# A change to a kernel

A Trainium2 kernel in Tile. Each change is traced through the code before it is run; then its result is given, and at the end why.

## The inputs

From the reference program:

~~~python
D_MODEL = 1024
BATCH = 1
SEQ = 1024
DEPTH = 1
CHUNK = 64
LEFT_CHUNKS = 8
BAND = (LEFT_CHUNKS + 1) * CHUNK
ATT_HEADS = 8
ATT_HEAD_DIM = 64
ATT_WIDTH = ATT_HEADS * ATT_HEAD_DIM
MAX_REL = 128
LRU_WIDTH = D_MODEL
LRU_BLOCKS = 16
LRU_BLOCK = LRU_WIDTH // LRU_BLOCKS
CONV_WIDTH = 4
LRU_C = 8.0
D_FF = 2816
N_SUB = 3
EPS = 1e-6
PROJ_SIZES = (ATT_WIDTH, ATT_WIDTH, ATT_WIDTH, LRU_WIDTH, LRU_WIDTH, D_MODEL, D_MODEL)
PROJ_WIDTH = sum(PROJ_SIZES)
kernel_name = "hybrid_chunked_attn_rglru_macaron_block"
_drawn_inputs = setup_inputs
def setup_inputs(seed: int = 0) -> dict:
    key = jax.random.key(seed)
    ks = jax.random.split(key, 24)
    L, D, F, W = DEPTH, D_MODEL, D_FF, LRU_WIDTH
    nrm = lambda k, shape, fan_in: jax.random.normal(k, shape, jnp.float32) * (fan_in ** -0.5)
    u = jax.random.uniform(ks[20], (L, W), jnp.float32, 0.9, 0.999)
    p = u ** (1.0 / LRU_C)
    lam = jnp.log(p) - jnp.log1p(-p)
    return {
        "x": jax.random.normal(ks[0], (BATCH, SEQ, D), jnp.float32),
        "c": jax.random.normal(ks[1], (BATCH, D), jnp.float32),
        "w_ada": nrm(ks[2], (L, D, N_SUB * 3 * D), D) * 0.5,
        "b_ada": 0.02 * jax.random.normal(ks[3], (L, N_SUB * 3 * D), jnp.float32),
        "norm_pre": 1.0 + 0.05 * jax.random.normal(ks[4], (L, N_SUB, D), jnp.float32),
        "norm_post": 1.0 + 0.05 * jax.random.normal(ks[5], (L, N_SUB, D), jnp.float32),
        "ffn1_w_gu": nrm(ks[6], (L, D, 2 * F), D),
        "ffn1_w_down": nrm(ks[7], (L, F, D), F),
        "w_in": nrm(ks[8], (L, D, PROJ_WIDTH), D),
        "rel_bias": 0.5 * jax.random.normal(ks[9], (L, ATT_HEADS, 2 * MAX_REL + 1), jnp.float32),
        "conv_w": nrm(ks[10], (L, CONV_WIDTH, W), CONV_WIDTH),
        "conv_b": 0.02 * jax.random.normal(ks[11], (L, W), jnp.float32),
        "lru_wa": nrm(ks[12], (L, LRU_BLOCKS, LRU_BLOCK, LRU_BLOCK), LRU_BLOCK),
        "lru_ba": 0.02 * jax.random.normal(ks[13], (L, W), jnp.float32),
        "lru_wx": nrm(ks[14], (L, LRU_BLOCKS, LRU_BLOCK, LRU_BLOCK), LRU_BLOCK),
        "lru_bx": 0.02 * jax.random.normal(ks[15], (L, W), jnp.float32),
        "lru_lambda": lam,
        "w_att_o": nrm(ks[16], (L, ATT_WIDTH, D), ATT_WIDTH),
        "w_rec_o": nrm(ks[17], (L, W, D), W),
        "w_out": nrm(ks[18], (L, D, D), D),
        "ffn2_w_gu": nrm(ks[19], (L, D, 2 * F), D),
        "ffn2_w_down": nrm(ks[21], (L, F, D), F),
    }
def setup_inputs(seed=0):
    import zlib
    import numpy as np
    out = dict(_drawn_inputs(seed))
    spreads = {}
    factors = {'norm_post': 3.156, 'rel_bias': 3.193, 'conv_b': 3.043, 'lru_ba': 26.935, 'lru_bx': 8.0}
    for name, (base, spread) in spreads.items():
        noise = np.random.default_rng([zlib.crc32(name.encode()), seed]).standard_normal(out[name].shape)
        drawn = base * np.exp(spread * noise) if base else spread * noise
        out[name] = __import__('jax').numpy.asarray(drawn.astype(out[name].dtype))
    for name, factor in factors.items():
        out[name] = (out[name] * factor).astype(out[name].dtype)
    return out
~~~

## The kernel

This version passes the check below. Parts that the changes do not touch are left out, as marked.

~~~python
from contextlib import ExitStack
from functools import partial
from types import SimpleNamespace
import concourse.bass as bass
import concourse.tile as tile
from concourse import mybir
from concourse.masks import make_identity
from concourse._compat import with_exitstack
F32 = mybir.dt.float32
F32R = mybir.dt.float32r
BF16 = mybir.dt.bfloat16
AF = mybir.ActivationFunctionType
ALU = mybir.AluOpType
PE_ENGINE = mybir.EngineType.PE
CORE_ENGINES = {PE_ENGINE, mybir.EngineType.DVE, mybir.EngineType.Activation, mybir.EngineType.Pool}
ALL_ENGINES = {
    mybir.EngineType.PE, mybir.EngineType.DVE, mybir.EngineType.Activation, mybir.EngineType.Pool, mybir.EngineType.SP
}
PSUM = bass.MemoryType.PSUM
DRAM = bass.MemoryType.DRAM
P = 128
S = 1024
D = 1024
KB = D // P
SB = S // P
DFF = 2816
NF = DFF // P
HEADS = 8
HD = 64
AW = 512
EPS = 1e-6
# ... lines 32 to 38 stand in the diff
GATES = (2, 0, 2, 4)
NORM_ACT = ()
DIRECT = {0: 4, 2: 3}
KEPT_FROM = 5
FIRST_HALF = (((0, 1), (), ()), ((2, 3), (0,), ()), ((), (1, 2), ()), ((), (3,), (0, 1)), ((), (), (2, 3)))
@with_exitstack
def kernel_body(
    ctx: ExitStack,
    tc: tile.TileContext,
    x, c, w_ada, b_ada, norm_pre, norm_post, ffn1_w_gu, ffn1_w_down, w_in, rel_rows,
    conv_w, conv_b, lru_wa, lru_ba, lru_wx, lru_bx, lru_lambda, w_att_o, w_rec_o,
    w_out, ffn2_w_gu, ffn2_w_down, out,
    upto: int = 3,
):
    nc = tc.nc
    x = x[0]
    out = out[0]
    w_ada = w_ada[0]
    w_in = w_in[0]
    cpool = ctx.enter_context(tc.tile_pool(name="cpool", bufs=1))
    hpool = ctx.enter_context(tc.tile_pool(name="hpool", bufs=16))
    wpool = ctx.enter_context(tc.tile_pool(name="wpool", bufs=4))
    pool = ctx.enter_context(tc.tile_pool(name="pool", bufs=1))
    dpool = ctx.enter_context(tc.tile_pool(name="dpool", bufs=1, space=DRAM))
    cnt = [0]
    tmp = [None]
    def nm(s):
        cnt[0] += 1
        return f"{s}_{cnt[0]}"
    def t4(name, dtype=F32, shape=(P, 1024)):
        return pool.tile(list(shape), dtype, tag="t4", bufs=22, name=nm(name))
    def tu(name, dtype=F32, shape=(P, 1024)):
        return tmp[0].tile(list(shape), dtype, tag="u", bufs=3, name=nm(name))
    def tv(name, shape=(P, 512)):
        return tmp[0].tile(list(shape), F32, tag="v", bufs=2, name=nm(name))
    def small(name, n=1):
        return cpool.tile([P, n], F32, tag=f"small{n}", bufs=12 if n == 1 else 2, name=nm(name))
    ident = cpool.tile([P, P], F32, name="ident")
    make_identity(nc, ident)
    ones_r = cpool.tile([P, P], F32R, name="ones_r")
    nc.vector.tensor_scalar(ones_r, ident, 0.0, 1.0, op0=ALU.mult, op1=ALU.add)
    ones = ones_r.bitcast(F32)
    nhalf = cpool.tile([P, 1], F32, name="nhalf")
    nc.vector.memset(nhalf, -0.5)
    ps = [None]
    nbank = [6]
    def bank(name):
        return ps[0].tile([P, 512], F32, tag="ps", bufs=nbank[0], name=nm(name))
# ... lines 87 to 90 left out
        return ps[0].tile([P, 512], F32, tag="tr", bufs=2, name=nm(name))
    colsA = cpool.tile([P, 104], F32, name="colsA")
    colsB = cpool.tile([P, 64], F32, name="colsB")
    def load_columns():
        rowsC = tu("rowsC", shape=(P, P))
        nc.scalar.dma_start(rowsC[0:8, :], c.rearrange("o (k p) -> (o k) p", p=P))
        rowsA = tu("rowsA", shape=(P, P))
# ... lines 98 to 109 left out
    def load_columns_b():
        rowsB = tu("rowsB", shape=(P, P))
# ... lines 112 to 121 left out
    def split(raw, hi, lo, eng=None):
        nc.scalar.copy(hi, raw)
        (eng or nc.vector).tensor_tensor(lo, raw, hi.bitcast(F32), op=ALU.subtract)
    def prep(src, shape, eng=None, spare=False):
        raw = wpool.tile(shape, F32, tag="raw", bufs=3, name=nm("raw"))
        nc.sync.dma_start(raw, src)
        if spare:
            hi, lo = t4("wh", F32R, shape), t4("wl", F32R, shape)
# ... lines 130 to 156 left out
    BANK = "needs a bank"
    def ada_acc(v, alloc):
        acc = alloc("acc")
        for k in range(KB):
            if raw_home[0] == "t4":
                raw = t4("rawa")
            elif raw_home[0] == "u":
                raw = tu("rawa")
            else:
                raw = wpool.tile([P, 1024], F32, tag="raw", bufs=3, name=nm("rawa"))
# ... lines 167 to 176 left out
    def ada_cols(v):
        acc = None
        for acc in ada_acc(v, tu):
# ... lines 180 to 187 left out
        sub, kind = divmod(v, 3)
        badd = colsA[:, 8 + v * 8 : 16 + v * 8]
        if kind == 0:
            nc.vector.tensor_tensor(scol[sub], pc[:, 0:KB], badd, op=ALU.add)
        else:
            sc = small("adat", KB)
            nc.vector.tensor_tensor(sc, pc[:, 0:KB], badd, op=ALU.add)
            nc.vector.scalar_tensor_tensor(
                acol[sub], sc, 1.0, colsA[:, 80 + sub * 8 : 88 + sub * 8], op0=ALU.add, op1=ALU.mult
# ... lines 197 to 200 left out
    class FirstModulation:
        def __init__(self, j0, n, per):
            self.j0, self.n, self.per, self.tiles = j0, n, per, []
        def load(self, q0=0, q1=None):
            width = self.n * P
            for q in range(q0, KB // self.per if q1 is None else q1):
                t = t4("rawa", shape=(P, self.per, 2, width))
# ... lines 208 to 239 left out
    gate_d = {sub: dpool.tile([P, D], F32, name=f"gate{sub}") for sub in (1, 2)}
    def load_gate(sub):
        gtile[sub] = tmp[0].tile([P, D], F32, tag="gate", bufs=1, name=nm("gate"))
        nc.sync.dma_start(gtile[sub], gate_d[sub])
    def ada_gate(sub, res_w, alloc=tu):
        v = sub * 3 + 2
# ... lines 246 to 250 left out
        gtile[sub] = g
        bb = tu("bb")
        nc.sync.dma_start(bb, brow(b_ada[0, v * D : (v + 1) * D]))
        for h in range(2):
            sl = slice(h * 512, (h + 1) * 512)
            ah, al = (tmp[0].tile([P, 512], F32R, tag="junk", bufs=2, name=nm("acch")) for _ in range(2))
            split(acc[:, sl], ah, al)
            yield BANK
            pg = trbank("pg")
            nc.tensor.matmul(pg, ones_r, ah, start=True, stop=False)
            nc.tensor.matmul(pg, ones_r, al, start=False, stop=True)
            nc.vector.tensor_tensor(g[:, sl], pg, bb[:, sl], op=ALU.add)
        bb2 = tu("bb2")
        nc.sync.dma_start(bb2, brow(norm_post[0, sub]))
        nc.vector.scalar_tensor_tensor(g, g, res_w, bb2, op0=ALU.mult, op1=ALU.mult)
        if sub in gate_d:
            nc.sync.dma_start(gate_d[sub], g)
        yield
    bgq = []
    at = [None]
    def bg(n=1, banks=True):
        for _ in range(n):
            while bgq and (banks or at[0] is not BANK):
                try:
                    at[0] = next(bgq[0])
                    break
                except StopIteration:
                    at[0] = None
                    bgq.pop(0)
    def bg_flush():
        while bgq:
            bg()
    def rstd_of(src, eps):
        junk = tmp[0].tile([P, D], BF16, tag="junk", bufs=2, name=nm("junk"))
        r = small("rstd")
        nc.scalar.activation(junk, src, AF.Square, scale=D ** -0.5, accum_out=r)
        nc.gpsimd.tensor_scalar(r, r, eps, None, op0=ALU.add)
        nc.gpsimd.tensor_tensor(r, r, nhalf, op=ALU.pow)
        return r
    def new_h():
        hh = [hpool.tile([P, S], F32R, tag="h", bufs=16, name=nm("hh")) for _ in range(KB)]
        hl = [hpool.tile([P, S], F32R, tag="h", bufs=16, name=nm("hl")) for _ in range(KB)]
        return hh, hl
    def lo_h(sh, k, h32, hh, hl, eng=None):
        sl = slice(sh * 512, (sh + 1) * 512)
        (eng or nc.vector).tensor_tensor(hl[k][:, sl], h32, hh[k][:, sl].bitcast(F32), op=ALU.subtract)
    whole_h = {}
    def evac_h(sub, sh, k, pt, hh, hl, on_act, with_lo=True, eng=None):
# ... lines 299 to 305 stand in the diff
            h32 = tv("h32")
        if on_act:
            nc.scalar.activation(h32, pt, AF.Identity, bias=sf, scale=sc)
        else:
            nc.vector.tensor_scalar(h32, pt, sc, sf, op0=ALU.mult, op1=ALU.add)
        if with_lo:
            lo_h(sh, k, h32, hh, hl, eng)
        return h32
    def make_h(sub, sh, xhs, hh, hl, ks=range(KB), on_act=(1, 0), eng=None):
        for k in ks:
            pt = trbank("pt")
            for i in range(4):
                nc.tensor.transpose(pt[:, i * P : (i + 1) * P], xhs[i][:, k * P : (k + 1) * P], ident)
            evac_h(sub, sh, k, pt, hh, hl, on_act[k % 2], eng=eng)
    class Epilogue:
        def __init__(self, sub, xin, xout, eps, make):
            self.sub, self.xin, self.xout, self.eps, self.make = sub, xin, xout, eps, make
            self.y, self.r, self.r2, self.xr = {}, {}, {}, {}
            self.ready, self.todo = [], []
        def fetch(self, sb, alloc=tu):
            if sb < SB and sb not in self.xr:
                self.xr[sb] = alloc("xr")
                nc.sync.dma_start(self.xr[sb], self.xin[sb * P : (sb + 1) * P, :])
        def push(self, sb, y):
            if sb == SB - 1:
                self.drain(2)
            if sb < LATE:
                self.update(sb - 1)
            self.put(sb, y)
            self.norm(sb - 3)
            if sb < LATE:
                self.square(sb - 1)
            else:
                self.norm(4)
            self.fetch(sb + 1, t4 if sb == SB - 2 else tu)
        def put(self, sb, y):
            self.fetch(sb)
            self.y[sb] = y
            self.r[sb] = rstd_of(y, self.eps)
            nc.vector.tensor_tensor(y, y, gtile[self.sub], op=ALU.mult)
        def update(self, sb):
            if sb not in self.r:
                return
            xr, y = self.xr[sb], self.y[sb]
            nc.vector.scalar_tensor_tensor(xr, y, self.r.pop(sb), xr, op0=ALU.mult, op1=ALU.add)
# ... lines 351 to 357 left out
        def norm(self, sb):
            if sb not in self.r2:
                return
            if sb in NORM_ACT:
                nc.scalar.activation(self.y[sb], self.xr[sb], AF.Copy, scale=self.r2.pop(sb))
            else:
                nc.vector.tensor_scalar(self.y[sb], self.xr[sb], self.r2.pop(sb), None, op0=ALU.mult)
            if sb % 4 == 3:
                self.ready += [(sb // 4, k) for k in range(KB)]
        def drain(self, n, **kw):
            for _ in range(min(n, len(self.ready))):
                half, k = self.ready.pop(0)
                self.make(half, [self.y[half * 4 + i] for i in range(4)], (k,), **kw)
        def finish(self, head, wait=HEAD_WAIT):
            for i, _ in enumerate(head):
                if i >= wait or (self.ready and self.ready[0][0] == 0):
                    self.drain(1)
                if i == 0:
                    for sb in (SB - 3, SB - 2, SB - 1):
                        self.update(sb)
                    self.norm(SB - 3)
                if i == 1:
                    self.square(SB - 3)
                    self.square(SB - 2)
                if i == 2:
                    self.square(SB - 1)
                    self.norm(SB - 3)
                if i == 3:
                    self.norm(SB - 2)
                if i == 5:
                    self.norm(SB - 1)
            self.drain(KB)
        def push_last(self, sb, y, pd):
            self.fetch(sb)
            xr = self.xr[sb]
            g = gtile[self.sub]
            sq = [small("sq"), small("sq")]
            halves = [slice(0, 512), slice(512, 1024)]
            junk = [tmp[0].tile([P, D], BF16, tag="junk", bufs=2, name=nm("junk")) for _ in range(2)]
# ... lines 397 to 409 left out
    def mm3(dst, w, kk, xhk, xlk, sh, first, last):
        sl = slice(sh * 512, (sh + 1) * 512)
        wh, wl = w
        nc.tensor.matmul(dst, wh[:, kk, :], xhk[:, sl], start=first, stop=False)
        nc.tensor.matmul(dst, wh[:, kk, :], xlk[:, sl], start=False, stop=False)
        nc.tensor.matmul(dst, wl[:, kk, :], xhk[:, sl], start=False, stop=last)
    def proj(w, xh, xl, shs=(0, 1), n=KB):
        dst = [bank("pj") for _ in shs]
        for k in range(n):
            for d, sh in zip(dst, shs):
                mm3(d, w, k, xh[k], xl[k], sh, k == 0, k == n - 1)
        return dst
    ORDER = (1, 2, 6, 5, 7, 3, 4)
    def ffn(sub, w_gu, w_down, hh, hl, xin, xout):
        w_gu, w_down = w_gu[0], w_down[0]
        act_d = dpool.tile([DFF, S], F32, name=f"act{sub}")
        act_s = dpool.tile([DFF, S], F32, name=f"acts{sub}")
        down_s = dpool.tile([DFF, D], F32, name=f"downs{sub}")
        direct = DIRECT[sub]
        h1, h2 = slice(0, 512), slice(512, 1024)
# ... lines 430 to 437 left out
        def load(fb, i):
            if fb >= NF or (fb, i) in wts or (fb, i) in raws:
                return
            spare = fb == 2 and sub == 0
            shape = [P, KB, P]
            if spare or fb > direct and i == 1:
                raw = t4("sr", F32, shape)
            elif fb == 1 and sub == 0:
                raw = tu("sr", F32, shape)
            else:
                raw = wpool.tile(shape, F32, tag="raw", bufs=3, name=nm("raw"))
# ... lines 449 to 451 left out
        def cut(fb, i):
            if (fb, i) not in raws:
                return
            raw, spare = raws.pop((fb, i))
            shape = [P, KB, P]
            if spare:
                hi, lo = t4("sh", F32R, shape), t4("sl", F32R, shape)
# ... lines 459 to 461 left out
            split(raw, hi, lo, nc.gpsimd if fb < direct and sub == 0 else nc.vector)
            wts[fb, i] = hi, lo
        def load_half(fb, i, half):
            shape = [P, KB, P]
            if half == 0:
                if fb == 2:
                    raw = t4("sr", F32, shape)
                elif fb == 1:
                    raw = tu("sr", F32, shape)
                else:
                    raw = wpool.tile(shape, F32, tag="raw", bufs=3, name=nm("raw"))
# ... lines 473 to 481 left out
        def cut_high(fb, i, half):
            raw, spare = raws[fb, i]
            shape = [P, KB, P]
            if half == 0:
                if spare:
                    wts[fb, i] = t4("sh", F32R, shape), t4("sl", F32R, shape)
                else:
                    wts[fb, i] = tuple(wpool.tile(shape, F32R, tag=t, bufs=4, name=nm(t)) for t in ("wh", "wl"))
            ks = slice(half * 4, half * 4 + 4)
            nc.scalar.copy(wts[fb, i][0][:, ks], raw[:, ks])
        def cut_low(fb, i, half):
            ks = slice(half * 4, half * 4 + 4)
            hi, lo = wts[fb, i]
            raw = raws[fb, i][0]
            nc.vector.tensor_tensor(lo[:, ks], raw[:, ks], hi[:, ks].bitcast(F32), op=ALU.subtract)
            if half == 1:
                raws.pop((fb, i))
        def part(fb, sh, k):
            for i in range(2):
                if k == 0:
                    acc[fb, sh, i] = bank("pj")
                mm3(acc[fb, sh, i], wts[fb, i], k, hh[k], hl[k], sh, k == 0, k == KB - 1)
        def high_first(fb, sh, k):
            sl = slice(sh * 512, (sh + 1) * 512)
            xh, xl = hh[k][:, sl], hl[k][:, sl]
            if k == 0:
                for i in range(2):
                    acc[fb, sh, i] = bank("pj")
            for m in (xh, xl):
                for i in range(2):
                    wh, wl = wts[fb, i]
                    for w in (wh, wl) if m is xh else (wh,):
                        nc.tensor.matmul(
                            acc[fb, sh, i], w[:, k, :], m, start=k == 0 and m is xh and w is wh, stop=k == KB - 1 and m is xl
                        )
        def finish(fb, sh, alloc=None):
            gate_mul(fb, sh, acc.pop((fb, sh, 0)), acc.pop((fb, sh, 1)), alloc or tv)
        def fetch_raw():
            for i in range(2):
                load(0, i)
            load(1, 0)
        def fetch(n):
            for fb in range(n):
                for i in range(2):
                    load(fb, i)
# ... lines 527 to 587 stand in the diff
            nc.vector.tensor_tensor(hl[kk][:, h2], dif[kk], hh[kk][:, h2].bitcast(F32), op=ALU.subtract)
        summing = sums()
        def sum_step(n=1):
            for _ in range(n):
                next(summing, None)
        def moving(i, kk):
            if i in (4, 5, 6):
                t = hs[i, kk]
                return t[:, 0], t[:, 1]
            k, sl = {1: (kk, h1), 2: (kk + 4, h1), 3: (kk + 4, h2), 7: (kk, h2)}[i]
            return hh[k][:, sl], hl[k][:, sl]
        mixed, first_sum = {}, {}
        first_of = [None]
        def mix(fb, i):
            if fb >= NF:
                return
            g, u = raws[fb, 0][0], raws[fb, 1][0]
            a, b, c, e = g[:, :4], g[:, 4:], u[:, :4], u[:, 4:]
            def pool(out, p, q, op):
                nc.gpsimd.tensor_tensor(out, p, q, op=op)
            if i == 1:
                s1 = first_sum[fb] = tv("wsum", shape=(P, 4, P))
                pool(s1, c, e, ALU.add)
                pool(c, a, c, ALU.subtract)
            s1 = first_sum[fb]
            src = {1: a, 2: b, 6: a, 5: s1, 7: c, 3: b, 4: e}[i]
            if i == 6:
                pool(a, s1, a, ALU.subtract)
            tag = ("wh", "wl")[ORDER.index(i) % 2]
            t = wpool.tile([P, 2, 4, P], F32R, tag=tag, bufs=4, name=nm("wm"))
            nc.scalar.copy(t[:, 0], src)
            nc.vector.tensor_tensor(t[:, 1], src, t[:, 0].bitcast(F32), op=ALU.subtract)
            if i == 6:
                pool(b, b, a, ALU.subtract)
            mixed[fb, i] = t
        def product(fb, i, dst, first, last):
            t = mixed.pop((fb, i))
            for kk in range(4):
                xh, xl = moving(i, kk)
                nc.tensor.matmul(dst, t[:, 0, kk, :], xh, start=first and kk == 0, stop=False, skip_group_check=True)
                nc.tensor.matmul(dst, t[:, 0, kk, :], xl, start=False, stop=False, skip_group_check=True)
                nc.tensor.matmul(dst, t[:, 1, kk, :], xh, start=False, stop=last and kk == 3, skip_group_check=True)
        def block(fb, after):
            act, uv, pp = t4("act"), (tu if sub == 2 else t4)("mixes"), tu("pp", shape=(P, 512))
            low, upp, u, v = act[:, h1], act[:, h2], uv[:, h1], uv[:, h2]
# ... lines 633 to 635 left out
            def run(i, dst, first):
                product(fb, i, dst, first, True)
# ... lines 638 to 642 left out
            nc.scalar.activation(low, u, AF.Silu)
# ... lines 644 to 649 left out
            nc.scalar.copy(pp, b3)
            after(5)
            run(7, chain, False)
            vec(pp, chain, pp)
            after(7)
            run(3, b3, False)
            vec(v, b3, v)
            nc.scalar.activation(upp, v, AF.Silu)
            vec(upp, upp, pp, ALU.mult)
            after(3)
            run(4, chain, False)
            vec(low, low, chain, ALU.mult)
            after(4)
            nc.sync.dma_start(act_d[fb * P : (fb + 1) * P, :], act)
            if fb % 2 == 0:
                first_of[0] = act
            elif fb - 1 >= direct:
                kept[fb - 1, fb] = first_of[0], act
        def head():
            for fb in range(2):
                for k in range(KB):
                    part(fb, 0, k)
                    yield
                finish(fb, 0)
            load(2, 0)
            load(2, 1)
            for k in range(KB):
                yield
                part(0, 1, k)
            finish(0, 1, tu)
            cut(2, 0)
            cut(2, 1)
            for k in range(KB):
                part(1, 1, k)
                sum_step()
            finish(1, 1, tu)
        def up_phase(started):
            for fb in range(started, direct):
                for i in range(2):
                    load(fb, i)
                    cut(fb, i)
            for i in range(2):
                load(direct, i)
            mixed_first = 0
            for fb in range(started, direct):
# ... lines 695 to 701 stand in the diff
            def first_needs():
                sum_step(100)
                for i in ORDER[:4]:
                    if (direct, i) not in mixed:
                        mix(direct, i)
                        yield
                for kk in range(4):
                    differences(kk)
                    yield
                for i in ORDER[4:]:
                    mix(direct, i)
                    yield
            needs = first_needs()
# ... lines 715 to 723 stand in the diff
            load(direct + 1, 0)
            load(direct + 1, 1)
            for fb in range(direct, NF):
                def after(i):
                    mix(fb + 1, i)
                    next(jobs, None)
                    if i == 3:
                        if next(early, BANK) is BANK and sub == 0:
                            raw_home[0] = "u"
                            bg(1)
                            raw_home[0] = "raw"
                    if fb == NF - 1 and i in ORDER[4:]:
                        units.fetch(ORDER[4:].index(i) + 1)
                ready[0] = fb
                block(fb, after)
                for i in range(2):
                    raws.pop((fb + 1, i), None)
                    load(fb + 2, i)
            ready[0] = NF
        PAIRS = NF // 2
        STREAM = (1, 2, 6, 5, 7, 3, 4)
        act_of = {1: (act_d, 0, 0), 2: (act_d, 1, 0), 4: (act_d, 1, 1), 6: (act_s, 0, 0),
                  7: (act_s, 0, 1), 3: (act_s, 1, 0), 5: (act_s, 1, 1)}
        down_of = {1: (w_down, 0, 0), 2: (w_down, 1, 0), 3: (w_down, 1, 1), 5: (down_s, 0, 0),
                   7: (down_s, 0, 1), 4: (down_s, 1, 0), 6: (down_s, 1, 1)}
        ready = [0]
        def rows(t, fb):
            return t[fb * P : (fb + 1) * P, :]
        kept = {}
        def pair_load(j, weights):
            if not weights and (2 * j, 2 * j + 1) in kept:
                return kept.pop((2 * j, 2 * j + 1))
            src = w_down if weights else act_d
            top, bot = t4("top"), t4("bot")
            nc.sync.dma_start(top, rows(src, 2 * j))
            nc.sync.dma_start(bot, rows(src, 2 * j + 1))
            return top, bot
        def pair_steps(j, weights, top, bot):
            t1, t2, b1, b2 = top[:, h1], top[:, h2], bot[:, h1], bot[:, h2]
            add, sub_ = ALU.add, ALU.subtract
            if weights:
                return (t1, t2, t1, sub_), (t2, b2, t2, sub_), (b2, b2, t1, sub_), (b1, b1, b2, sub_)
            return (b2, t2, b2, add), (t2, t1, t2, sub_), (t1, b2, t1, sub_), (b1, b1, t1, sub_)
        def all_sums():
            reload_ = [j for j in range(PAIRS) if 2 * j < direct]
# ... lines 769 to 773 left out
            def step(hurry=False):
                nonlocal n
                n += 1
                while ending and (hurry or ending[0][0] + 2 <= n):
                    _, dst, j, tiles = ending.pop(0)
                    for k in range(2):
                        nc.scalar.dma_start(rows(dst, 2 * j + k), tiles[k])
                if todo and not loaded and not ending:
                    loaded.append((*todo[0], *pair_load(*todo.pop(0))))
# ... lines 783 to 785 left out
            while todo or loaded or later:
                if later and ready[0] > 2 * later[0] + 1:
                    j = later.pop(0)
                    job = j, False, *pair_load(j, False)
                elif loaded:
                    job = loaded.pop()
# ... lines 792 to 802 left out
        class Units:
# ... lines 804 to 810 left out
            def load(self, n):
                while self.loaded < min(n, len(self.order)):
                    p, j = self.order[self.loaded]
                    if self.loaded % 2 and p in STREAM[:4]:
                        raw = t4("rawd", F32, (P, 2, 512))
                    else:
                        raw = wpool.tile([P, 2, 512], F32, tag="raw", bufs=3, name=nm("rawd"))
                    for o, (t, k, half) in enumerate((act_of[p], down_of[p])):
                        nc.sync.dma_start(raw[:, o], rows(t, 2 * j + k)[:, (h1, h2)[half]])
                    self.raws[p, j] = raw
                    self.loaded += 1
            def fetch(self, n):
                self.load(n)
                while self.n < min(n, len(self.order)):
                    p, j = self.order[self.n]
                    raw = self.raws.pop((p, j))
                    if p == STREAM[-1] and j >= KEPT_FROM:
                        hi, lo = t4("dh", F32R, (P, 2, 512)), t4("dl", F32R, (P, 2, 512))
# ... lines 829 to 833 left out
            def take(self, p, j, ahead):
# ... lines 835 to 837 left out
                return self.got.pop((p, j))
        units = Units()
        def down_phase(make, ahead):
            epi = Epilogue(sub, xin, xout, EPS, make)
            half = SB // 2
            tail = make is None
            def mm(dst, i, ops, first, last):
                hi, lo = ops
                tk = slice(i * P, (i + 1) * P)
                for n, (a_, w_) in enumerate(((hi, hi), (hi, lo), (lo, hi))):
                    nc.tensor.matmul(
                        dst, a_[:, 0, tk], w_[:, 1, :], start=first and n == 0, stop=last and n == 2,
# ... lines 850 to 852 left out
            def copy(sb, sl, src):
                if sb not in yacc:
                    yacc[sb] = t4("yacc")
# ... lines 856 to 858 left out
            reads = {
                1: ((copy, 0, h1),), 2: ((add, 0, h1),), 6: ((copy, 0, h2),),
                5: ((copy, half, h2), (add, 0, h2)), 7: ((add, half, h2),), 3: ((add, 0, h2),),
            }
            chain = [bank("px"), bank("px"), trbank("px"), trbank("px")]
            tr_home[0], raw_home[0] = "ps", "t4"
            for p in STREAM[:-1]:
                own = p in (1, 6, 7)
                dst = chain if own else [bank("pv") for _ in range(4)]
                for j in range(PAIRS):
                    ops = units.take(p, j, 3)
                    for i in range(half):
                        mm(dst[i], i, ops, j == 0 and p not in (6, 7), j == PAIRS - 1)
                    next(jobs, None)
                    bg(1, own)
                    if p == 3 and j % 2 == 1:
                        n = (0, 1, 2, 3, SB - 1)[j // 2]
                        epi.fetch(n, tu if n < 3 else t4)
                if p == 2:
                    for _ in jobs:
# ... lines 879 to 882 left out
                for op, sb0, sl in reads[p]:
                    for i in range(half):
                        op(sb0 + i, sl, dst[i])
# ... lines 886 to 902 left out
            for i in range(half):
# ... lines 904 to 914 left out
                copy(sb, h1, chain[i])
# ... lines 916 to 925 left out
            if ahead:
                epi.finish(ahead.head(), L_WAIT)
# ... lines 928 to 931 left out
        return SimpleNamespace(
            run=run, load=load, cut=cut, load_half=load_half, cut_half=cut_half, cut_low=cut_low, high_first=high_first, cut_high=cut_high, part=part, finish=finish, sum_step=sum_step,
# ... lines 934 to 937 left out
    def lru_constants():
# ... lines 939 to 941 left out
        ax, ee, den, s_, s2, pl = (col(n) for n in ("ax", "ee", "den", "s", "s2", "pl"))
# ... lines 943 to 952 left out
        v.tensor_tensor(s2, s_, s_, op=ALU.mult)
        v.tensor_scalar(pl, s2, 1.0 / 15, 1.0 / 13, op0=ALU.mult, op1=ALU.add)
        for q in (11, 9, 7, 5, 3, 1):
            v.tensor_tensor(pl, pl, s2, op=ALU.mult)
# ... lines 957 to 970 left out
    def lru_phase(hh, hl, tail):
        rec_h, rec_l = [], []
        def gate_w(b):
            raw = wpool.tile([P, 2, P], F32, tag="raw", bufs=3, name=nm("rawg"))
# ... lines 975 to 982 left out
        def xr_part(b, sh, pj, st):
            sl = slice(sh * 512, (sh + 1) * 512)
            if sh == 0:
                st["xr"], st["xc"] = tu("xr"), t4("xc")
# ... lines 987 to 991 left out
        def conv(b, st):
# ... lines 993 to 999 left out
            for sh in range(2):
# ... lines 1001 to 1004 left out
                nc.vector.tensor_tensor(l, xc[:, sl], h.bitcast(F32), op=ALU.subtract)
                st["xh"].append(h)
                st["xl"].append(l)
        def yr_part(b, sh, pj, st):
            sl = slice(sh * 512, (sh + 1) * 512)
            if sh == 0:
                st["y"] = t4("y") if b < 2 else tmp[0].tile([P, S], F32, tag="gate", bufs=1, name=nm("y"))
            nc.scalar.copy(st["y"][:, sl], pj)
            if sh == 1:
                st["g"] = tu("g")
# ... lines 1015 to 1020 left out
        def gates(b, st, wts):
            wh, wl = wts
            tr, ti = t4("tr"), t4("ti")
            for sh in range(2):
                sl = slice(sh * 512, (sh + 1) * 512)
                for i, (dst, bias) in enumerate(((tr, lru["ha"]), (ti, lru["hx"]))):
                    pg = trbank("pgate") if i == 0 else bank("pgate")
                    mm3(pg, (wh, wl), i, st["xh"][sh], st["xl"][sh], 0, True, True)
                    nc.scalar.activation(dst[:, sl], pg, AF.Tanh, bias=bias[:, b : b + 1], scale=0.5)
            st["tr"], st["ti"] = tr, ti
        def scan(b, st):
            tr, ti = st["tr"], st["ti"]
            cp, cm = lru["cp"][:, b : b + 1], lru["cm"][:, b : b + 1]
            a, q = t4("a"), t4("q")
# ... lines 1035 to 1043 left out
            rh, rl = t4("rh", F32R), t4("rl", F32R)
            nc.scalar.copy(rh, a)
            nc.vector.tensor_tensor(rl, a, rh.bitcast(F32), op=ALU.subtract)
            rec_h.append(rh)
            rec_l.append(rl)
        st = [dict() for _ in range(KB)]
# ... lines 1050 to 1060 left out
        def head():
            for b in range(2):
                d = [bank("pj"), bank("pj")]
                for k in range(KB):
                    for i, kind in enumerate("xy"):
                        mm3(d[i], wts.got[kind, b], k, hh[k], hl[k], 0, k == 0, k == KB - 1)
# ... lines 1067 to 1069 left out
        def rest():
            for kind, part in (("x", xr_part), ("y", yr_part)):
                (pj,) = proj(wts.got[kind, 0], hh, hl, (1,))
                part(0, 1, pj, st[0])
            conv(0, st[0])
            for b in range(KB):
                n = b + 1
                shs = (1,) if n == 1 else (0, 1)
                if n < KB:
                    for sh, pj in zip(shs, proj(wts["x", n], hh, hl, shs)):
# ... lines 1080 to 1082 left out
                if n < KB:
                    for sh, pj in zip(shs, proj(wts["y", n], hh, hl, shs)):
# ... lines 1085 to 1098 left out
    def rec_out_phase(hh, hl, rec_h, rec_l, wts, part):
        def gate(n):
            tg = tu("tg")
            for sh, pj in enumerate(proj(wts["gr", n], hh, hl)):
# ... lines 1103 to 1117 left out
    def att_phase(hh, hl, wts0, tg_dram, n_ga):
# ... lines 1119 to 1125 left out
        ):
# ... lines 1127 to 1157 left out
            def pproj(w, sh):
# ... lines 1159 to 1161 left out
                for k in range(KB):
                    for i, (a, b) in enumerate(((wh, hh), (wh, hl), (wl, hh))):
# ... lines 1164 to 1169 left out
            def qk(p, out_t):
                src = wts0 if p == 0 else wts
                q0, q1 = t4("q0", F32R), t4("q1", F32R)
                sc = HD ** -0.5
                for sh in range(2):
# ... lines 1175 to 1178 left out
                    nc.vector.scalar_tensor_tensor(
                        q0[up, sl], pj[lo_], sc, q0[lo_, sl].bitcast(F32), op0=ALU.mult, op1=ALU.subtract
                    )
                    nc.vector.scalar_tensor_tensor(
                        q1[lo_, sl], pj[up], sc, q1[up, sl].bitcast(F32), op0=ALU.mult, op1=ALU.subtract
                    )
                    yield 1.0
                kt = [[t4("k0h", F32R), t4("k0l", F32R)], [t4("k1h", F32R), t4("k1l", F32R)]]
                for sh in range(2):
                    sl = slice(sh * 512, (sh + 1) * 512)
                    pj = yield from pproj(src["k", p], sh)
                    for h, own in enumerate((lo_, up)):
# ... lines 1191 to 1193 left out
                        nc.vector.tensor_tensor(kl[own, sl], pj[own], kh[own, sl].bitcast(F32), op=ALU.subtract)
# ... lines 1195 to 1197 left out
            def vproj(half, out_t):
                vt = []
                for sp in range(4):
                    pv = bank("pv")
                    for j in range(2):
                        tk = slice((2 * sp + j) * P, (2 * sp + j + 1) * P)
                        dst = pv[:, j * 256 : (j + 1) * 256]
                        for k in range(KB):
                            wh, wl = wts["v", half, k // 4]
                            kk = k % 4
                            for i, (a, b) in enumerate(((hh, wh), (hh, wl), (hl, wh))):
                                nc.tensor.matmul(
                                    dst, a[k][:, tk], b[:, kk, :], start=k == 0 and i == 0, stop=k == KB - 1 and i == 2
                                )
                                yield 0.5
                    t = t4("vt", F32R)
# ... lines 1214 to 1216 left out
                    nc.vector.tensor_tensor(t5[:, :, 1:3, :], src, t5[:, :, 0::3, :].bitcast(F32), op=ALU.subtract)
# ... lines 1218 to 1276 left out
            def probs_t(u, pe):
# ... lines 1278 to 1286 left out
                nc.vector.tensor_tensor(lo, src, hi.bitcast(F32), op=ALU.subtract)
                return tt
            def values(u, tt):
# ... lines 1290 to 1293 left out
                if p not in atts:
                    atts[p] = (t4("atth", F32R), t4("attl", F32R))
                pv = pvs[0]
                dst = pv[:, qb % 2, :, :].rearrange("p a n -> p (a n)")
                for i in range(nk):
                    nc.tensor.matmul(
                        dst, vslice(p, h, kb0 + i), tt[:, i, :, :].rearrange("p a n -> p (a n)"),
                        start=i == 0, stop=i == nk - 1,
                    )
                if qb % 2 == 1:
# ... lines 1304 to 1312 left out
                    nc.vector.tensor_tensor(al[own, cols], of[own], ah[own, cols].bitcast(F32), op=ALU.subtract)
# ... lines 1314 to 1321 left out
            def weight_of(p):
                return sum({"qk": 96.0, "v": 96.0, "ga": 48.0}[k] for k, _ in plan[p])
            with tc.manual_schedule(engines={PE_ENGINE}):
                load_bias(0)
                for _ in qk(0, qkt):
                    pass
                pe_next = scores(units[0])
                for _ in vproj(0, vts):
# ... lines 1330 to 1332 left out
                def fill(share):
                    nonlocal gen, credit
                    credit += share
                    while gen is not None and credit > 0:
                        try:
                            credit -= next(gen)
# ... lines 1339 to 1373 left out
    def merge_phase(hh, hl, att_h, att_l, tg_dram, n_ga, part):
# ... lines 1375 to 1386 left out
        def gate(n):
            tg = tu("tga")
            if n < n_ga:
                nc.sync.dma_start(tg, tg_dram[n * P : (n + 1) * P, :])
            else:
                for sh, pj in enumerate(proj(wts["ga", n], hh, hl)):
# ... lines 1393 to 1395 left out
        for i, n in enumerate(order):
            tg = nxt
            pr = tu("part")
# ... lines 1399 to 1406 left out
            h, l = t4("mh", F32R), t4("ml", F32R)
            nc.scalar.copy(h, tg)
            nc.vector.tensor_tensor(l, tg, h.bitcast(F32), op=ALU.subtract)
            mh[n], ml[n] = h, l
        return mh, ml
    def out_phase(mh, ml, xin, xout, make, ahead):
# ... lines 1413 to 1422 left out
        def mm(dst, sb, w, kp):
            wh, wl = w
            tk = slice(sb * P, (sb + 1) * P)
            for t in range(2):
                k = kp * 2 + t
                nc.tensor.matmul(dst, mh[k][:, tk], wh[:, t, :], start=k == 0, stop=False)
                nc.tensor.matmul(dst, mh[k][:, tk], wl[:, t, :], start=False, stop=False)
                nc.tensor.matmul(dst, ml[k][:, tk], wh[:, t, :], start=False, stop=k == KB - 1)
        def put(sb, dh, po):
            if dh == 0:
                ys[sb] = t4("y")
            nc.scalar.copy(ys[sb][:, dh * 512 : (dh + 1) * 512], po)
        def group(sh, dh, between):
            po = [bank("po") for _ in range(4)]
# ... lines 1437 to 1445 left out
        with tc.manual_schedule(engines=CORE_ENGINES):
# ... lines 1447 to 1470 left out
            epi.finish(ahead.head(), HEAD_WAIT)
# ... lines 1472 to 1477 left out
    def startup(f1, hh, hl):
# ... lines 1479 to 1481 left out
        def load_x(sbs):
            for sb in sbs:
                xt[sb] = t4("x0")
# ... lines 1485 to 1503 left out
        def h_act(sh, k, on_act=True):
            return evac_h(0, sh, k, tp.pop((sh, k)), hh, hl, on_act, False)
        def h_lo(sh, k, h32):
            lo_h(sh, k, h32, hh, hl)
        def h_all(sh, k, on_act=True):
# ... lines 1509 to 1522 left out
        def setting(st, j):
            st.set(cols.pop((st, j)), j, j + 1)
        s0, s1, s2, s3 = stages
# ... lines 1526 to 1528 left out
        s1.load(0, 2)
        load_w(0, (2,))
        s1.load(2, 4)
# ... lines 1532 to 1539 left out
        def warming(sb, n):
            for _ in range(n):
# ... lines 1542 to 1563 left out
        s2.load()
# ... lines 1565 to 1567 left out
        s1.sum(0, 1)
# ... lines 1569 to 1572 left out
        s1.sum(1, KB, ch(0))
        columns(s1, 0)
        trans(0, 2)
        s1.sum(1, 2, ch(1))
        setting(s1, 0)
        h = h_act(0, 2)
        s1.sum(2, 5, ch(1))
        h_lo(0, 2, h)
        s1.sum(5, KB, ch(1))
        f1.high_first(0, 0, 2)
        f1.part(1, 0, 2)
        columns(s1, 1)
# ... lines 1585 to 1587 left out
        s2.sum(0, 1)
        setting(s1, 1)
        h = h_act(0, 3)
        s2.sum(1, 3)
# ... lines 1592 to 1595 left out
        s2.sum(3, 6)
        s2.sum(6, KB, ch(0))
        f1.part(2, 0, 3)
        columns(s2, 0)
        trans(0, 4)
        for fb in range(3):
# ... lines 1602 to 1604 left out
        setting(s2, 0)
        h = h_act(0, 4)
        f1.cut_low(0, 1, 1)
        s2.sum(6, KB, ch(1))
        h_lo(0, 4, h)
        f1.high_first(0, 0, 4)
        columns(s2, 1)
# ... lines 1612 to 1615 left out
        setting(s2, 1)
# ... lines 1617 to 1624 left out
        f1.high_first(0, 0, 5)
        f1.part(1, 0, 5)
        mean_x(5)
        mean_x(6)
        f1.part(2, 0, 5)
        columns(s3, 0)
        trans(0, 6)
        setting(s3, 0)
        h = h_act(0, 6)
        s3.sum(6, KB, ch(1))
        h_lo(0, 6, h)
        mean_x(7)
        f1.load(3, 0)
        f1.high_first(0, 0, 6)
        columns(s3, 1)
        trans(0, 7)
        setting(s3, 1)
        h_all(0, 7)
        norm_x(4)
        norm_x(5, True)
        f1.part(1, 0, 6)
        f1.part(2, 0, 6)
        f1.load(3, 1)
        skew_bias_rows()
        norm_x(6)
        norm_x(7, True)
        f1.part(0, 0, 7)
        f1.part(1, 0, 7)
        trans(1, 0)
        h_all(1, 0)
        f1.part(2, 0, 7)
        trans(1, 1)
        f1.finish(0, 0, tu)
        h_lo(1, 1, h_act(1, 1, True))
        trans(1, 2)
        for k in range(KB):
            f1.part(0, 1, k)
            if k + 2 < KB:
                h_lo(1, k + 2, h_act(1, k + 2, k % 2 == 0))
            if k < 2:
                f1.finish(k + 1, 0, tu)
            if k + 3 < KB:
                trans(1, k + 3)
        f1.finish(0, 1)
        for fb in (1, 2):
# ... lines 1670 to 1676 stand in the diff
    with tc.tile_pool(name="psA", bufs=1, space=PSUM) as psA, tc.tile_pool(name="tmpA", bufs=1) as tmpA:
        ps[0], tmp[0] = psA, tmpA
        with tc.manual_schedule(engines=ALL_ENGINES):
            hh, hl = new_h()
            f1 = ffn(0, ffn1_w_gu, ffn1_w_down, hh, hl, x, out if upto == 1 else x1)
            startup(f1, hh, hl)
        bgq.extend([ada_gate(0, 0.5), ada_cols(3), ada_cols(4)])
        if upto == 1:
            f1.run(None, None, 3)
            return
        nxt = new_h()
        lru_run = lru_phase(*nxt, rec_specs())
        f1.run(lambda sh, xhs, ks, **kw: make_h(1, sh, xhs, *nxt, ks, **kw), lru_run, 3)
        hh, hl = nxt
        rec_h, rec_l, wts = lru_run.rest()
        part = dpool.tile([D, S], F32, name="part")
        tg_dram = dpool.tile([D, S], F32, name="tg_dram")
        bgq.extend([ada_cols(6), ada_cols(7), ada_gate(1, 1.0), ada_gate(2, 0.5)])
        rec_out_phase(hh, hl, rec_h, rec_l, wts, part)
    n_ga = sum(GATES)
    att_h, att_l = att_phase(hh, hl, wts, tg_dram, n_ga)
    with tc.tile_pool(name="psB", bufs=1, space=PSUM) as psB, tc.tile_pool(name="tmpC", bufs=1) as tmpC:
        ps[0], tmp[0] = psB, tmpC
        nbank[0] = 6
        load_gate(1)
        mh, ml = merge_phase(hh, hl, att_h, att_l, tg_dram, n_ga, part)
        nxt = new_h()
        f2 = ffn(2, ffn2_w_gu, ffn2_w_down, *nxt, x2, out)
        out_phase(mh, ml, x1, x2, lambda sh, xhs, ks: make_h(2, sh, xhs, *nxt, ks), f2)
        load_gate(2)
        f2.run(None, None, 2)
_INS = ['x', 'c', 'w_ada', 'b_ada', 'norm_pre', 'norm_post', 'ffn1_w_gu', 'ffn1_w_down', 'w_in', 'rel_rows',
        'conv_w', 'conv_b', 'lru_wa', 'lru_ba', 'lru_wx', 'lru_bx', 'lru_lambda', 'w_att_o', 'w_rec_o',
        'w_out', 'ffn2_w_gu', 'ffn2_w_down']
_OUTS = [((1, 1024, 1024), 'float32')]
def _layout(inputs):
    import numpy as _np
    d = {k: _np.ascontiguousarray(v) for k, v in inputs.items()}
    rb = d.pop("rel_bias")[0]
    far = _np.repeat(rb[:, 256:257], 512, axis=1)
    d["rel_rows"] = _np.ascontiguousarray(_np.concatenate([far, rb[:, 255:0:-1]], axis=1))
    return d
def kernel(**inputs):
    import concourse.bacc as _bacc
    import concourse.tile as _tile
# ... lines 1722 to 1739 left out
~~~

## The check

Each version is built for the chip and then run in the instruction-level simulator with its race detector on. The run must end, and the outputs must be finite and agree with the reference within bounds. A version can fail by a data race, a semaphore race, a deadlock, NaN or inf, wrong values, a read of memory that it has not written, or a refusal by the build. The simulator fills memory that was never written with NaN and refuses most reads of bytes that still belong to an earlier tile. Tile gives a tile its slot at its first write; tiles of one tag take their slots in the order in which the code first writes them, while other ready work may be reordered; a deadlock over slots is found when the kernel is built.

## Change 1, to the kernel above

~~~diff
--- before.py
+++ after.py
@@ -32,7 +32,6 @@
 NEG = -1e30
 HEAD_WAIT = 13
 LATE = 6
-FIRST_NEEDS = (1,) * 8
 L_WAIT = 11
 SHARE = (3, 4, 4, 5, 5)
 LEFT = 40.0
@@ -299,7 +298,7 @@
         sl = slice(sh * 512, (sh + 1) * 512)
         sc, sf = acol[sub][:, k : k + 1], scol[sub][:, k : k + 1]
         nc.scalar.activation(hh[k][:, sl], pt, AF.Identity, bias=sf, scale=sc)
-        if sub == 2 and sh == 1:
+        if sub != 1 and sh == 1:
             whole_h[k] = t4("whole")
             h32 = whole_h[k][:, sl]
         else:
@@ -527,61 +526,31 @@
                     cut(fb, i)
         hs, dif = {}, {}
         def sums():
-            recon = {}
-            def whole(kk):
-                if kk < 4:
-                    recon[kk] = top, bot = t4("top"), t4("bot")
-                    for dst, k in ((top, kk), (bot, kk + 4)):
-                        nc.gpsimd.tensor_tensor(dst, hh[k].bitcast(F32), hl[k].bitcast(F32), op=ALU.add)
             def high(i, kk, s32):
                 hs[i, kk] = t4("hs", F32R, (P, 2, 512))
                 nc.scalar.copy(hs[i, kk][:, 0], s32)
             def low(i, kk, s32):
                 t = hs[i, kk]
                 nc.vector.tensor_tensor(t[:, 1], s32, t[:, 0].bitcast(F32), op=ALU.subtract)
-            if sub == 2:
-                for kk in range(4):
-                    top, bot = whole_h.pop(kk), whole_h.pop(kk + 4)
-                    w_, x_, y_, z_ = top[:, h1], top[:, h2], bot[:, h1], bot[:, h2]
-                    s1, s2 = tv("hsum"), tv("hsum")
-                    for dst, k in ((w_, kk), (y_, kk + 4)):
-                        nc.vector.tensor_tensor(dst, hh[k][:, h1].bitcast(F32), hl[k][:, h1].bitcast(F32), op=ALU.add)
-                    nc.vector.tensor_tensor(s1, x_, w_, op=ALU.subtract)
-                    high(5, kk, s1)
-                    yield
-                    nc.vector.tensor_tensor(s2, z_, s1, op=ALU.subtract)
-                    high(6, kk, s2)
-                    nc.vector.tensor_tensor(z_, z_, x_, op=ALU.subtract)
-                    dif[kk] = z_
-                    nc.vector.tensor_tensor(y_, y_, s2, op=ALU.subtract)
-                    high(4, kk, y_)
-                    yield
-                    low(5, kk, s1)
-                    low(6, kk, s2)
-                    low(4, kk, y_)
-                    yield
-                return
-            whole(0)
-            yield
             for kk in range(4):
-                top, bot = recon.pop(kk)
+                top, bot = whole_h.pop(kk), whole_h.pop(kk + 4)
                 w_, x_, y_, z_ = top[:, h1], top[:, h2], bot[:, h1], bot[:, h2]
                 s1, s2 = tv("hsum"), tv("hsum")
+                for dst, k in ((w_, kk), (y_, kk + 4)):
+                    nc.vector.tensor_tensor(dst, hh[k][:, h1].bitcast(F32), hl[k][:, h1].bitcast(F32), op=ALU.add)
                 nc.vector.tensor_tensor(s1, x_, w_, op=ALU.subtract)
                 high(5, kk, s1)
-                whole(kk + 1)
+                yield
                 nc.vector.tensor_tensor(s2, z_, s1, op=ALU.subtract)
                 high(6, kk, s2)
-                yield
-                low(5, kk, s1)
+                nc.vector.tensor_tensor(z_, z_, x_, op=ALU.subtract)
+                dif[kk] = z_
                 nc.vector.tensor_tensor(y_, y_, s2, op=ALU.subtract)
                 high(4, kk, y_)
                 yield
+                low(5, kk, s1)
                 low(6, kk, s2)
-                nc.vector.tensor_tensor(z_, z_, x_, op=ALU.subtract)
-                yield
                 low(4, kk, y_)
-                dif[kk] = z_
                 yield
         def differences(kk):
             nc.scalar.copy(hh[kk][:, h2], dif[kk])
@@ -695,7 +664,7 @@
                 for k in range(KB):
                     part(fb, 0, k)
                     sum_step()
-                    if sub == 2 and k > 2 and mixed_first < 4:
+                    if k > 2 and mixed_first < 4:
                         mix(direct, ORDER[mixed_first])
                         mixed_first += 1
                 finish(fb, 0)
@@ -715,9 +684,8 @@
             for fb in range(started, direct):
                 for k in range(KB):
                     part(fb, 1, k)
-                    if fb == direct - 1 and k < (4 if sub == 2 else len(FIRST_NEEDS)):
-                        for _ in range(FIRST_NEEDS[k]):
-                            next(needs)
+                    if fb == direct - 1 and k < 4:
+                        next(needs)
                 finish(fb, 1)
             for _ in needs:
                 pass
@@ -1670,7 +1638,7 @@
             for k in range(KB):
                 f1.part(fb, 1, k)
                 f1.sum_step()
-            f1.finish(fb, 1)
+            f1.finish(fb, 1, tu)
     x1 = dpool.tile([S, D], F32, name="x1")
     x2 = dpool.tile([S, D], F32, name="x2")
     early = mixer_constants()
~~~

### Trace

1. The hunks, in order.
 - `FIRST_NEEDS` is removed at the head.
 - `evac_h`: for `sub` 0 and `sh` 1, `h32` becomes half of a `t4("whole")` tile (tag `t4`, 22 slots) in place of `tv("h32")` (tag `v`, 2 slots).
 - `sums`: the `recon`/`whole` path with GpSimd adds goes, and `sub` 0 takes the `sub` 2 path through `whole_h`. It touches `t4`, `tv` and `hs`.
 - `up_phase`, first loop: `mix(direct, ...)` now runs for `sub` 0 too when k > 2.
 - `up_phase`, second loop: `next(needs)` runs at k < 4 for both subs.
 - `startup`: `f1.finish(fb, 1, tu)` for fb 1 and 2.

2. Names. The only printed reader of `FIRST_NEEDS` is the replaced condition in the second loop. `recon` and `whole` are read only inside `sums`. No printed reader remains.

3. Who fills `whole_h` for `sub` 0? `h_act(sh, k)` calls `evac_h(0, sh, k, ..., hh, hl, on_act, False)`. In the second half, `h_all(1, 0)` runs for k = 0, `h_act(1, 1, True)` for k = 1, and the loop's `h_act(1, k + 2, ...)` for k = 2 to 7. That makes eight keys, 0 to 7. `sums` pops `whole_h.pop(kk)` and `whole_h.pop(kk + 4)` for kk 0 to 3, each key once. The first `sum_step` comes at `f1.part(1, 1, 0)`, after all eight. `sub` 1 does not write the dict, and `sub` 2 finds it empty.

4. Are both halves of each tile written before a read? `evac_h` writes `whole_h[k][:, sl]` with `sl` = 512:1024, which is `x_` or `z_`. `w_` and `y_` are 0:512 and are written by the VectorE add of `hh[k][:, h1]` and `hl[k][:, h1]`, ahead of `s1 = x_ - w_`. Half 0 of `hl` was filled by `h_lo(0, k, h)` or `h_all(0, 7)`; some calls for low k are left out, yet `part(·, 0, k)` needs the same values. All operands are in SBUF and fp32, [P, 512], legal on VectorE.

5. Arithmetic. The old path gave `top = hh + hl` over 1024 columns. Now the h2 half is the unsplit value and the h1 half the reconstructed one. `s1 = x - w`, `s2 = z - s1`, `dif = z - x`, `y - s2` are the same four results as before. `z_ = z_ - x_` overwrites z after `s2` has read it, and `low(4, kk, y_)` reads the updated `y_`, which is what `high(4)` copied. No changed value appears.

6. Do `s1`, `s2` starve tag `v`? There are three yields per kk, 12 in all. Steps for fb 1 are 1 to 8. Step 8 ends in the second segment of kk = 2, with both `hsum` tiles awaiting `low`. A `tv` in `finish(1, 1)` would need a third slot before `low(5, 2)` in a fixed order. The last hunk passes `tu` there, so that cycle is closed. For fb 2, steps 9 to 12 finish the generator and 13 to 16 do nothing. `finish(0, 1)` still takes `tv`, before any `hsum`. The `h32` tiles of half 0 are finished by then.

7. Tag `u`, 3 slots. The earlier `finish(0, 0, tu)` and `finish(k + 1, 0, tu)` use the same allocator. The fb 1 raws on `tu` are released by their cuts, which precede `finish(0, 0, tu)`. `bgq` is filled only after `startup`. No long holder is visible during `finish(1, 1, tu)`.

8. Tag `t4` under the fixed order of `ALL_ENGINES`. During the half 1 transposes the live tiles are x0 for blocks 4 to 7 (4), the spare fb 2 `sh`/`sl` pairs (4) and the growing wholes (8): 16 of 22. The stages' `rawa` tiles end with `columns(s3, 1)`, before `trans(1, 0)`. Then x0 ends at `trans(1, 7)`. In `sums`, at kk the wholes left are 8 - kk and the `hs` tiles reach 3kk + 3: at most 11, 13, 15, 17. With four fb 2 tiles the peak is at most 21. The old path at kk = 3 held 12 `hs`, `top`, and four `bot`, 17, with the same four beside it. Whether left-out code such as `skew_bias_rows` or `norm_x` holds further `t4` tiles at `h_all(1, 0)` cannot be read; at least six slots stand free there.

9. `up_phase` with `started` 3, `direct` 4. Only fb = 3 runs. At k = 3, 4, 5, 6 it issues `mix(4, 1)`, `mix(4, 2)`, `mix(4, 6)`, `mix(4, 5)`. `raws[4, 0]` and `raws[4, 1]` come from `load(direct, i)` just above. Both are on tag `raw`: fb 3's two are given up by `cut(3, i)` before, so three slots suffice.

10. Tags `wh`/`wl`, 4 slots each. fb 3 holds two of each. The mixes for ORDER positions 0 to 3 take `wh`, `wl`, `wh`, `wl`: two more of each, 4 of 4. fb 0 and 1 weights ended in `startup`. Positions 4 to 6 (`wh`, `wl`, `wh`) come only after `part(3, 1, 7)` has been issued, when fb 3's tiles have their last readers. It fits.

11. `first_sum[4] = tv("wsum")` is first written at k = 3, after the `hsum` tiles have ended at step 12. Its last reader is `mix(4, 5)` at k = 6, before `finish(3, 0)` asks for `tv`. Order 1, 2, 6, 5 also keeps the in-place updates of `a`, `b`, `c` as before.

12. Does `differences` overwrite `hh[kk][:, h2]` too soon? In `first_needs` all four keys are already in `mixed`, so that loop yields nothing. `next(needs)` after `part(3, 1, 0)` gives `differences(0)`; after k = 1, 2, 3 come 1, 2, 3. Each overwrites a block that `part(3, 1, k)` has just read for the last time. No later fb below `direct` exists. The write after the PE read is traced on the same tile, so Tile orders it. Later `moving(7, kk)` wants the difference, and i = 3 reads kk + 4, untouched. `needs` has seven yields, so four calls cannot exhaust it.

13. Removed GpSimd adds carried no hand-written semaphore. VectorE replaces them through tracked tiles; same-engine read-after-write, which the Trainium skill's VectorE page says needs a wait, is left to Tile's own dependencies.

14. Weighing. The riskiest new access is `t4("whole")` in the fixed-order startup, closed by the count of 16 then at most 21 of 22, with left-out holders the residue. A second is `differences` moved to k < 4, closed by `part(fb, 1, k)` standing before `next(needs)`. The forecast is a pass; if it fails, a slot deadlock would be the likely form.

Verdict before the run: it passes the check (chance of passing: 83 in 100).

### Result

The version passed the check. It also gave the right result on a Trainium2 chip.

## Why change 1 passed

A near version deadlocked:

~~~text
DeadlockException: Deadlock detected!
Tile raw_216_1258 (needed by I-1259, InstDMACopy from kernel.py::449) is waiting for a slot of tag 'raw' of pool 'wpool' (bufs=3); all of that tag's slots are held by raw_179_962, raw_180_964, raw_195_1108.
Tile a32_150_857 (needed by I-858, InstActivation from kernel.py::434) is waiting for a slot of tag 'v' of pool 'tmpA' (bufs=2); all of that tag's slots are held by hsum_145_837, hsum_146_838.
Tile pj_189_1037 (needed by I-1038, InstMatmult from kernel.py::412) is waiting for a slot of tag 'ps' of pool 'psA' (bufs=6); all of that tag's slots are held by pj_133_759, pj_134_763, pj_151_861, pj_152_865, pj_181_966, pj_182_970.
[cut]
~~~

From that version to this one:

~~~diff
--- before.py
+++ after.py
@@ -1639,5 +1639,5 @@
                 f1.part(fb, 1, k)
                 f1.sum_step()
-            f1.finish(fb, 1)
+            f1.finish(fb, 1, tu)
     x1 = dpool.tile([S, D], F32, name="x1")
     x2 = dpool.tile([S, D], F32, name="x2")
~~~

The easiest place to break is tag `v`, which has 2 slots in `tv`. In `startup`, fb 1 runs `f1.sum_step()` eight times. The new `sums` has three yields per `kk`, so step 7 writes `s1` for `kk` = 2, and step 8 writes `s2` and stops. `low(5, kk, s1)` and `low(6, kk, s2)` come at step 9, in fb 2's loop, after `f1.finish(1, 1)`. `startup` runs under `tc.manual_schedule(engines=ALL_ENGINES)`, so they cannot move ahead. `f1.finish(fb, 1, tu)` takes that call's temporary from tag `u` instead.

The near version had `f1.finish(fb, 1)`, whose default is `tv`. Its message shows this wait: `a32_150_857` wants a slot of tag `v`, held by `hsum_145_837` and `hsum_146_838`. The waits for `pj_189_1037` and `raw_216_1258` likely follow, since the blocked finish frees no banks; the message names no link between them.

The deciding rule, from the code and the message, is that a tile cannot take a third slot of a 2-slot tag while the readers that free the two stand later in a fixed order. The removed path had four yields per `kk` plus one after `whole(0)`. Step 8 there ended after `low(6, kk, s2)` of `kk` = 1, with both sums already read, so plain `f1.finish(fb, 1)` was safe.

The trace in hindsight. The forecast was right. Step 6 decided it: it counted three yields per `kk`, found step 8 in the second segment of `kk` = 2 with both sums awaiting `low`, and named `tu` as what closes the cycle. Step 14 ranked tag `t4` as the riskiest access and did not name tag `v`, where the near version stopped.

Steps 7 and 8 leaned on left-out lines for other holders of `u` and `t4`. The pass settles those doubts for the build, as it does the filling of `whole_h` in step 3 and the `wh`/`wl` count in step 10.

To carry over. When a generator stepped inside a fixed engine order gets a new yield layout, find which temporaries still await a reader at each point where the outer loop takes another tile of the same tag, and count them against its slots.
